# A change to a kernel

A Trainium2 kernel in raw Bass. Each change is traced through the code before it is run; then its result is given, and at the end why.

## The inputs

From the reference program:

~~~python
D_MODEL = 1024
BATCH = 1
SEQ = 1024
DEPTH = 1
CTX_LEN = 256
GRID_W = 64
GDN_HEADS = 4
GDN_DK = 128
GDN_DV = 128
GDN_CONV = 5
GDN_CHUNK = 64
DIFF_HEADS = 4
DIFF_DK = 64
DIFF_DV = 2 * DIFF_DK
Q_BLOCK = 128
ROPE_THETA = 10000.0
D_MIX = GDN_HEADS * GDN_DV + DIFF_HEADS * DIFF_DV
GDN_QK = GDN_HEADS * GDN_DK
GDN_QKV = 2 * GDN_QK + GDN_HEADS * GDN_DV
GDN_Z = GDN_HEADS * GDN_DV
GDN_GATES = 2 * GDN_HEADS
GDN_COLS = GDN_QKV + GDN_Z + 2 * GDN_GATES
DIFF_QK = DIFF_HEADS * 2 * DIFF_DK
DIFF_COLS = 2 * DIFF_QK + DIFF_HEADS * DIFF_DV
IN_COLS = GDN_COLS + DIFF_COLS
MOE_GROUPS = 4
EXPERTS_PER_GROUP = 8
N_EXPERTS = MOE_GROUPS * EXPERTS_PER_GROUP
TOPK_IN_GROUP = 2
D_EXPERT = 512
EXPERT_BLOCK = 128
LN_EPS = 1e-5
NORM_EPS = 1e-6
kernel_name = 'hybrid_gdn_diffattn_hmoe_block'
~~~

The reference program's inputs, by name, type and shape:

~~~text
x: float32 [1, 1024, 1024]
c: float32 [1, 1024]
ctx: float32 [1, 256, 1024]
c_ctx: float32 [1024]
w_ada: float32 [1, 1024, 6144]
b_ada: float32 [1, 6144]
w_in: float32 [1, 1024, 3600]
conv_w: float32 [1, 5, 1536]
gdn_a_log: float32 [1, 2, 4]
gdn_dt_bias: float32 [1, 2, 4]
gdn_norm_w: float32 [1, 128]
diff_lambda: float32 [1, 4, 64]
diff_norm_w: float32 [1, 128]
w_out: float32 [1, 1024, 1024]
ln1_g: float32 [1, 1024]
ln1_b: float32 [1, 1024]
w_router_group: float32 [1, 1024, 4]
b_router_group: float32 [1, 4]
w_router_expert: float32 [1, 1024, 32]
b_router_expert: float32 [1, 32]
w_expert_gate: float32 [1, 32, 1024, 512]
w_expert_up: float32 [1, 32, 1024, 512]
w_expert_down: float32 [1, 32, 512, 1024]
ln2_g: float32 [1, 1024]
ln2_b: float32 [1, 1024]
~~~

## The kernel

This version passes the check below. Parts that the changes do not touch are left out, as marked.

~~~python
import math
from contextlib import ExitStack, contextmanager
import numpy as np
import concourse.bass as bass
from concourse import mybir
F32 = mybir.dt.float32
I32 = mybir.dt.int32
F32R = mybir.dt.float32r
ALU = mybir.AluOpType
ACT = mybir.ActivationFunctionType
AX = mybir.AxisListType.X
P = 128
D = 1024
KD = D // P
SEQ, CTX = 1024, 256
TL, TC = SEQ // P, CTX // P
TT = TL + TC
TOK = SEQ + CTX
# ... lines 19 to 21 left out
NC = 512
CONV = 5
NMOD = 6 * D
NG, NE, EG = 4, 32, 8
DE = 512
SUB = 32
SUBS = P // SUB
QUADS = 2 * SEQ // P + NE // SUBS
BLOCKS = QUADS * SUBS
RANKS = BLOCKS + 4
PLAN_EXPERT, PLAN_QUADS, PLAN_EXPERTS, PLAN_BLOCKS = 0, NE, NE + 1, NE + 2
PLAN = PLAN_BLOCKS + 1
# ... lines 34 to 39 stand in the diff
LN_EPS, NORM_EPS = 1e-5, 1e-6
LAM_INIT = 0.8 - 0.6 * math.exp(0.0)
GDN_GATES_AT = 4 * HD
DIFF_AT = GDN_GATES_AT + 16
TAIL_AT = [DIFF_AT + HD, DIFF_AT, DIFF_AT + 2 * HD, 3 * HD]
BIG = 1.0e30
GATE_KINDS = 5
G_DECAY, G_NEGC, G_EGC, G_ETOT, G_TAIL = range(GATE_KINDS)
LEVELS32 = 5
class Link:
    def __init__(self, eng, sem):
        self.eng, self.sem, self.base, self.n = eng, sem, 0, 0
# ... lines 52 to 66 left out
class Machine:
    def __init__(self, nc, dram):
        self.nc, self.dram = nc, dram
        self.top, self.limit = 16512, 229312
        self.high = 229312 - 4 * (H * TOK + TT * HD + TT * 16)
        self.psum = nc.alloc_psum_tensor("psum", [P, 8 * NC], F32)
        self.keep = {}
    def sb(self, name, shape, dt=F32):
        size = 4 * int(np.prod(shape[1:]))
        t = self.nc.alloc_sbuf_tensor_at(name, shape, dt, offset=self.top)
        self.top += -(-size // 32) * 32
        assert self.top <= self.limit, f"{name} ends at {self.top}"
        return t
    def bank(self, b, n=NC, at=0):
        return self.psum[:, b * NC + at:b * NC + at + n]
    def sem(self, name, lasting=False):
        s = self.nc.alloc_semaphore(name)
        if not lasting:
            self.phase_sems.append(s)
        return s
    def scratch(self, name, shape, dt=F32):
        self.dram[name] = self.nc.dram_tensor(name, shape, dt, kind="Internal").ap()
        return self.dram[name]
def split_product(nc, out, x, w, first, final):
    for n, (a, b) in enumerate(((x[0], w[0]), (x[1], w[0]), (x[0], w[1]))):
        last = nc.tensor.matmul(out, a, b, start=(first and n == 0), stop=(final and n == 2))
    return last
def one(ap, i):
    return ap[bass.ds(i, 1)]
# ... lines 96 to 99 left out
def layer_norm_stats(nc, dve, link, st, mv, src, plain=False):
    for c in range(2):
        last = nc.vector.bn_stats(st[:, c, :], src[:, c * NC:(c + 1) * NC])
    link(last, plain=plain)
# ... lines 104 to 107 left out
class Modulation:
    def __init__(self, m, g, bank, ring, part):
        self.m, self.g, self.bank, self.ring, self.part = m, g, bank, ring, part
        self.loaded = [m.sem(f"ada_loaded{g}_{u}") for u in range(len(ring))]
        self.product, self.kept, self.turned, self.cols_kept = (
            m.sem(f"ada_{n}{g}") for n in ("product", "kept", "turned", "cols_kept"))
        self.w = m.dram["w_ada"].rearrange("(k p) (g n) -> g k p n", p=P, n=GW)
    def load(self, sp, k):
        u, n = k % len(self.ring), k // len(self.ring)
        if n:
            sp.wait_ge(self.product, k - len(self.ring) + 1)
        sp.dma_start(self.ring[u][:, :], self.w[self.g, k]).then_inc(self.loaded[u], 16)
    def multiply(self, pe, k):
        m, u, n = self.m, k % len(self.ring), k // len(self.ring)
        pe.wait_ge(self.loaded[u], 16 * n + 16)
# ... lines 123 to 130 left out
    def turn(self, pe, chunks, banks):
        m = self.m
        pe.wait_ge(self.kept, 1)
        for j in range(4):
            for c in chunks:
                at = 32 * c
                last = m.nc.tensor.matmul(m.bank(banks[c], 2, 2 * j), self.part[at:at + 32, j * P:(j + 1) * P],
                                          m.keep["ident"][at:at + 32, at:at + 2], start=True, stop=True, tile_position=(at, 0))
        last.then_inc(self.turned, 1)
    def keep_columns(self, dve, chunks, banks, first):
        m, modT = self.m, self.m.keep["modT"]
        dve.wait_ge(self.turned, 1)
        for n, c in enumerate(chunks):
            j = first + 4 * n
            last = m.nc.vector.tensor_copy(modT[:, j:j + 4, :], m.bank(banks[c], 8).rearrange("p (j r) -> p j r", r=2))
        last.then_inc(self.cols_kept, 1)
    def scale_columns(self, dve, scale):
        dve.wait_ge(self.cols_kept, 1)
        here = self.m.keep["modT"][:, scale * KD:(scale + 1) * KD, :]
        return self.m.nc.vector.tensor_scalar(here, here, 1.0, None, ALU.add)
def normed_input(m):
    nc, d = m.nc, m.dram
    mask = m.sb("mask", [P, 7, P])
    m.spare = {"masks": (m.top - 4 * 6 * P, m.top)}
    modT = m.sb("modT", [P, 5 * KD, 2])
# ... lines 156 to 158 left out
    m.keep.update(mask=mask, modT=modT, ident=mask[:, 0, :], ones=mask[:, 1, :], tri=[mask[:, 2, :], mask[:, 3, :]],
                  before=mask[:, 4, :], neg=[mask[:, 5, :], mask[:, 6, :]])
    m.keep.update(small=small, eps_ln=small[:, 68:69], eps_norm=small[:, 69:70])
    ident = m.keep["ident"]
    m.scratch("mod_rows", [6, D])
# ... lines 164 to 186 left out
    loaded = [m.sem(f"x_loaded{u}") for u in range(TT)]
# ... lines 188 to 199 left out
    with nc.Block() as block:
        @block.sync
        def _(sp):
            def load(t):
                sp.dma_start(xt[t][:, :], x[t]).then_inc(loaded[t], 16)
            load(0)
            sp.dma_start(craw[:, :, :], d["c_cols"].rearrange("p (k r) -> p k r", r=2)).then_inc(c_loaded, 16)
            sp.dma_start(small[:, :], d["small"]).then_inc(small_loaded, 16)
            load(1)
            sp.dma_start(mask[:, :, :], d["masks"].rearrange("p (s n) -> p s n", n=P)).then_inc(small_loaded, 16)
            for t in range(2, 7):
                load(t)
            for k in range(KD):
                if k < 3:
                    load(7 + k)
                ada.load(sp, k)
# ... lines 216 to 223 left out
        def _(act):
            def deviation(t):
                act.wait_ge(stats, t + 1)
                nc.scalar.activation(sd[t][:, :], mv[t][:, 1:2], ACT.Sqrt, bias=m.keep["eps_ln"]).then_inc(std, 1)
            def norm(t):
                act.wait_ge(shifted, t + 1)
                nc.scalar.activation(xt[t][:, :], xt[t][:, :], ACT.Identity, scale=sd[t][:, :], bias=nb[t][:, :]).then_inc(normed, 1)
# ... lines 231 to 233 left out
            def modulate(k, dst):
                for r, here in STREAMS:
                    last = nc.scalar.activation(dst[:, here], hT[:, k, here], ACT.Identity,
                                                scale=modT[:, KD + k, r:r + 1], bias=modT[:, k, r:r + 1])
# ... lines 238 to 256 left out
        def _(pe):
            def turn(t):
# ... lines 259 to 262 left out
                for k in range(KD):
                    last = nc.tensor.transpose(turned_x(t, k < LOW_K)[:, k % LOW_K, :], xt[t][:, k * P:(k + 1) * P], ident)
# ... lines 265 to 285 left out
        def _(dve):
            link = Link(dve, own)
            def measure(t):
                dve.wait_ge(loaded[t], 16)
# ... lines 290 to 298 left out
            def modulate(k):
                if k >= 2:
                    dve.wait_ge(rested, k - 1)
                for r, here in STREAMS:
                    last = nc.vector.tensor_scalar(h[k % 2][:, here], hT[:, k, here],
                                                   modT[:, KD + k, r:r + 1], modT[:, k, r:r + 1], ALU.mult, ALU.add)
# ... lines 305 to 323 left out
            for k in range(KD):
                if k in BY_ACT:
                    dve.wait_ge(by_act, BY_ACT.index(k) + 1)
                    src = made[k]
                else:
                    modulate(k)
                    src = h[k % 2]
                dve.wait_ge(headed, k + 1)
                nc.vector.tensor_tensor(hT_rest[:, k, :], src[:, :], hT_head[:, k, :], ALU.subtract).then_inc(rested, 1)
# ... lines 333 to 341 left out
def load_head(m, sp, c):
    if c == 0:
        sp.dma_start(m.keep["cw"][:, :], m.dram["conv_cols"]).then_inc(m.keep["cw_loaded"], 16)
    sp.dma_start(m.keep["wm"][c % 2][:, :, :], m.dram["w_in"][:, c * P:(c + 1) * P].rearrange("(k p) n -> p k n", p=P)
                 ).then_inc(m.keep["wm_loaded"][c % 2], 16)
def load_tail(m, sp, g):
    at, loaded = TAIL_AT[g], m.keep["wt_loaded"][g % 2]
    sp.dma_start(m.keep["wt"][g % 2][:, :, 0:NC], m.dram["w_in"][:, at:at + NC].rearrange("(k p) n -> p k n", p=P)).then_inc(loaded, 16)
    if TAIL_AT[g] == DIFF_AT + 2 * HD:
        gates = m.dram["w_in"][:, GDN_GATES_AT:DIFF_AT].rearrange("(k p) n -> p k n", p=P)
        sp.dma_start(m.keep["wt"][g % 2][:, :, NC:], gates).then_inc(loaded, 16)
# ... lines 353 to 355 left out
def delta_inputs(m):
    nc, d, ident, hT_head, hT_rest = (m.nc, m.dram, m.keep["ident"], m.keep["hT_head"], m.keep["hT_rest"])
# ... lines 358 to 378 left out
    raw = [m.sb(f"raw{u}", [P, TT, P]) for u in range(2)]
# ... lines 380 to 392 left out
    QK = 2 * H
# ... lines 394 to 399 left out
    with nc.Block() as block:
# ... lines 401 to 409 left out
        def _(pool):
# ... lines 411 to 414 left out
            for c in range(PARTS):
                u, h = c % 2, c % H
                if c >= H:
                    pool.wait_ge(normed if c < QK else kept, c + 1)
                    src = nrm[u] if c < QK else raw[u]
                    dst = d["k" if c < QK else "v"][:, :, h * P:(h + 1) * P].rearrange("t p n -> p t n")
                    pool.dma_start(dst, src[:, :, :]).then_inc(tok_stored[u], 16)
# ... lines 422 to 428 left out
        def _(pe):
# ... lines 430 to 439 left out
            def turn(c):
                pe.wait_ge(silued, c + 1)
                pe.wait_ge(kept, c)
                for t in range(tiles(c)):
                    at = t * P + (gap if t >= TL else 0)
                    last = nc.tensor.transpose(m.psum[:, 3 * NC + t * P:3 * NC + (t + 1) * P],
                                               act_out[c % 2][:, at:at + P], ident)
                last.then_inc(turned, 1)
            def turn_back(c):
                pe.wait_ge(normed, c + 1)
                for g, t0 in enumerate(range(0, tiles(c), 4)):
# ... lines 451 to 453 left out
                    for t in range(t0, min(t0 + 4, tiles(c))):
                        last = nc.tensor.transpose(m.bank(6 + n % 2, P, (t - t0) * P), nrm[c % 2][:, t, :], ident)
# ... lines 456 to 477 left out
        def _(act):
            for c in range(PARTS + 1):
# ... lines 480 to 485 left out
                if c < PARTS:
# ... lines 487 to 490 left out
                    if c >= H or c < 2:
                        src = m.psum[:, SEQ:TOK] if c >= H else hT_head[:, 0, SEQ:TOK]
                        nc.scalar.activation(padded[u][:, 2 * gap + SEQ:2 * gap + TOK], src, ACT.Copy)
# ... lines 494 to 509 left out
                if c:
# ... lines 511 to 517 left out
                    nc.scalar.activation(raw[u][:, 0:n, :], m.psum[:, 3 * NC:3 * NC + n * P].rearrange("p (t n) -> p t n", n=P),
                                         ACT.Copy).then_inc(kept, 1)
                    if b < QK:
                        act.wait_ge(summed, b + 1)
                        nc.scalar.activation(sd[:, :], ssq[:, :], ACT.Sqrt, bias=m.keep["eps_norm"]).then_inc(rooted, 1)
        @block.vector
        def _(dve):
# ... lines 525 to 534 left out
            for c in range(PARTS):
# ... lines 536 to 555 left out
                if 1 <= c <= QK:
# ... lines 557 to 563 left out
                    link(nc.vector.tensor_tensor(nrm[u][:, 0:n, :], raw[u][:, 0:n, :], raw[u][:, 0:n, :], ALU.mult))
# ... lines 565 to 573 left out
                    nc.vector.tensor_tensor(nrm[u][:, 0:n, :], raw[u][:, 0:n, :], sd[:, 0:n].unsqueeze(2).to_broadcast([P, n, P]),
                                            ALU.mult).then_inc(normed, 1)
    m.top = top
def token_inputs(m):
    nc, d, ident = m.nc, m.dram, m.keep["ident"]
# ... lines 579 to 602 left out
    g_loaded, g_own, folded, softened, gated, sums, rows_kept, rows_stored_, tailed, exped, exped_e, decayed = (
        m.sem("dg_" + n) for n in ("loaded", "own", "folded", "softened", "gated", "sums", "rows_kept", "rows_stored", "tailed", "exped",
                                   "exped_e", "decayed"))
    K, Q, V, Z = range(4)
    PREPARE = 3
    items = [(g, t) for g in range(4) for t in (FIRST_TILES if g == K else range(TT if g == V else TL))]
    ends = [sum(g <= e for g, _ in items) for e in range(4)]
    turning = ends[Q]
    small_loaded = m.sem("d_small_loaded")
    read, roped, turned, turned_kept = (m.sem("d_" + n) for n in ("read", "roped", "turned", "turned_kept"))
    proj, headed, split = (m.keep["d_" + n] for n in ("proj", "headed", "split"))
    kept, stored = m.sem("d_kept"), m.sem("d_stored")
    at = m.high + 4 * H * TOK
    wa = [nc.alloc_sbuf_tensor_at(f"wa_late{u}", [P, GW], F32, offset=at + 4 * GW * u) for u in range(2)]
    parts = [nc.alloc_sbuf_tensor_at("ada_part_late0", [P, PIECE], F32, offset=at + 4 * 2 * GW),
# ... lines 618 to 623 stand in the diff
    own = m.sem("d_dve_link")
    stores = [(Q, t) for t in range(TL)] + [(Z, t) for t in range(TL)]
    def gate(k, r):
        return gates[:, :, :].rearrange("p t (k r h) -> p t k r h", k=2, r=2)[:, :, k, r, :]
    def span(g):
        return NC + 16 * (g == V)
    def right_bank(n):
        return m.bank((4, 7)[n % 2], NC + 16 - LEFT)
    def in_turn(before, item, after):
        for n, (g, t) in enumerate(items):
            if n == PREPARE + (ends[g - 1] if g else 0) and g + 1 < 4:
                before(g + 1)
            item(n, g, t)
            if 0 <= n - 2 < turning:
                after(n - 2, *items[n - 2])
    with nc.Block() as block:
        @block.sync
        def _(sp):
            sp.dma_start(rope[:, :, :, :], d["rope"].rearrange("(t p) (f n) -> p t f n", p=P, f=2)).then_inc(small_loaded, 16)
            sp.dma_start(rg[:, :, :, :], d["rep_gates"].rearrange("p (w r h) -> p w r h", w=2, r=2)).then_inc(g_loaded, 16)
            def store(n):
                g, t = stores[n]
                if g == Q:
                    sp.wait_ge(turned_kept, ends[K] + t + 1)
# ... lines 648 to 662 stand in the diff
                store(n)
            sp.wait_ge(proj, ends[Q])
            load_tail(m, sp, Z)
            sp.wait_ge(roped, turning)
# ... lines 667 to 673 stand in the diff
                    ahead.load_k(sp, r, s)
            sp.dma_start(ahead.compact[:, :, :], d["compact"].rearrange("p (s n) -> p s n", n=P // 4)).then_inc(ahead.compact_loaded, 16)
            for n in range(TL, 2 * TL):
                store(n)
                if n == TL + 4:
                    sp.wait_ge(rows_kept, 1)
                    sp.dma_start(d["gc_rows"].rearrange("r q n -> q r n"), rows[:, :, :]).then_inc(rows_stored_, 16)
                elif n == TL + 5:
                    sp.wait_ge(rows_stored_, 16)
                    for s in range(2):
                        for r in range(2):
                            ahead.load_row(sp, r, s)
# ... lines 686 to 691 stand in the diff
                for k in range(KD):
                    if part is ada[1] and k < 2:
                        pool.wait_ge(ada[0].product, KD - 1 + k)
                    part.load(pool, k)
            for r in range(2):
                ahead.mask_row(pool, r, 0)
        @block.tensor
        def _(pe):
            def product_in_two(n, x, w, first, final):
                for i, (a, b) in enumerate(((x[0], w[0]), (x[1], w[0]), (x[0], w[1]))):
                    for out, part in ((m.bank(n % 3, LEFT), b[:, 0:LEFT]), (right_bank(n), b[:, LEFT:])):
# ... lines 703 to 741 left out
            def turn(n, g, t):
# ... lines 743 to 745 left out
                for h in range(H):
                    last = nc.tensor.transpose(m.bank(5 + n % 2, P, h * P), rc[:, h * P:(h + 1) * P], ident)
# ... lines 748 to 752 left out
        def _(act):
# ... lines 754 to 765 left out
            def item(n, g, t):
# ... lines 767 to 771 left out
                if g == V and t == 8:
                    act.wait_ge(ada[0].turned, 1)
                    act.wait_ge(rows_stored[0], 32)
                if g == V and t == 9:
                    act.wait_ge(ada[1].turned, 1)
                    act.wait_ge(rows_stored[1], 32)
# ... lines 778 to 789 left out
            def soften():
# ... lines 791 to 795 left out
                nc.scalar.activation(ge[:, :, :, :, :], ge[:, :, :, :, :], ACT.Ln, bias=1.0).then_inc(softened, 1)
# ... lines 797 to 804 left out
            def keep_turned(n, g, t):
                act.wait_ge(turned, n + 1)
                src = m.bank(5 + n % 2)
                if g == K:
                    dst, src = dkT[:, :, t * P:(t + 1) * P], src.rearrange("p (h n) -> p h n", h=H)
                else:
                    free_stage()
                    dst = stage[:, :]
                nc.scalar.activation(dst, src, ACT.Copy).then_inc(turned_kept, 1)
# ... lines 814 to 818 left out
        def _(dve):
# ... lines 820 to 862 left out
            def step_gates():
# ... lines 864 to 867 left out
                for k, dst in ((0, gx[:, B]), (1, gx[:, A])):
                    cp(dst[:, 0, TC:TT, :], gate(k, 0)[:, 0:TL, :])
                    cp(dst[:, 0, 0:TC, :], gate(k, 0)[:, TL:TT, :])
                    for s in range(TT):
                        last = cp(dst[:, 1, s, :], gate(k, 1)[:, TT - 1 - s, :])
# ... lines 873 to 908 left out
class DeltaAhead:
# ... lines 910 to 925 left out
    def load_row(self, sp, r, s):
        row = self.m.dram["gc_rows"][r, s * H:(s + 1) * H, :].rearrange("h n -> (h n)").unsqueeze(0).to_broadcast([P, HD])
        sp.dma_start(self.rowb[r][s % 2][:, :, :].rearrange("p h n -> p (h n)"), row).then_inc(self.row_loaded[r][s % 2], 16)
    def load_k(self, sp, r, s):
        here = slice(self.tile(r, s) * P, (self.tile(r, s) + 1) * P)
        sp.dma_start(self.kT[r][s % 3][:, :, :], self.m.dram["kT"][:, :, here].rearrange("h p n -> p h n")
# ... lines 932 to 936 left out
    def decay(self, act, r, s):
        self.pool_row.wait(act, "RM", r, s)
        for h in range(H):
            last = self.m.nc.scalar.activation(self.dec[r][:, h, :], self.rowb[r][s % 2][:, h, :], ACT.Exp,
                                               bias=self.m.keep["G"][:, r, s, G_DECAY, h:h + 1])
        self.act_front.done(last, "dec", r, s)
def delta_rule(m):
    nc, d = m.nc, m.dram
# ... lines 945 to 1022 left out
    with nc.Block() as block:
        @block.sync
        def _(sp):
# ... lines 1026 to 1029 left out
            def load_kq(r, s):
# ... lines 1031 to 1034 left out
                for src, dst in ((d["kT"], kT), (d["qT"], qT))[:1 + with_out(s)]:
                    sp.dma_start(dst[r][s % 3][:, :, :], src[:, :, here].rearrange("h p n -> p h n")).then_inc(kq_loaded[r][s % 3], 16)
            def load_v(r, s):
                ago(dve_scan, sp, "R", r, s, 2)
                src = d["v"][tile(r, s)].rearrange("p (h n) -> p h n", h=H)
                sp.dma_start(vt[r][s % 2][:, :, :], src).then_inc(v_loaded[r][s % 2], 16)
            def load_k(r, s):
                ago(pe_scan, sp, "KV", r, s, 2)
                src = d["k"][tile(r, s)].rearrange("p (h n) -> p h n", h=H)
                sp.dma_start(kt[r][s % 2][:, :, :], src).then_inc(k_loaded[r][s % 2], 16)
# ... lines 1045 to 1241 left out
        def _(act):
            def copy(dst, src, scale=1.0):
                return nc.scalar.activation(dst, src, ACT.Copy, scale=scale)
# ... lines 1245 to 1302 left out
        def _(dve):
# ... lines 1304 to 1310 left out
            def turned(dst, src):
                return nc.vector.transpose(dst[:, :, :].rearrange("p h n -> p (h n)"), src[:, :, :].rearrange("p h n -> p (h n)"))
# ... lines 1313 to 1435 left out
class HeadOutputs:
    def __init__(self, m):
# ... lines 1438 to 1445 left out
        self.loaded = [m.sem(f"g_loaded{u}", lasting=True) for u in range(2)]
# ... lines 1447 to 1450 left out
    def load(self, sp, t):
        d, u = self.m.dram, t % 2
        if t >= 2:
            sp.wait_ge(self.kept, t - 1)
        for dst, src in ((self.of[u][:, :], d["o"][0, t + TC]), (self.orv[u][:, :], d["o"][1, TT - 1 - t]), (self.z[u][:, :], d["z"][t]),
                         (self.Y[u][:, H:, :].rearrange("p h n -> p (h n)"), d["od"][t])):
            sp.dma_start(dst, src).then_inc(self.loaded[u], 16)
    def first_heads(self, t):
        return self.Y[t % 2][:, 0:H, :].rearrange("p h n -> p (h n)")
    def join(self, dve, t):
        u = t % 2
        dve.wait_ge(self.loaded[u], 64 * (t // 2) + 64)
# ... lines 1463 to 1470 left out
    def root(self, act, t):
        ms = self.ms[t % 2][:, :]
        act.wait_ge(self.summed, t + 1)
        self.m.nc.scalar.activation(ms, ms, ACT.Sqrt, bias=self.m.keep["eps_norm"], scale=1.0 / P).then_inc(self.rooted, 1)
# ... lines 1475 to 1484 left out
    def turn(self, pe, t):
# ... lines 1486 to 1490 left out
        for k in range(KD):
            last = m.nc.tensor.transpose(m.psum[:, k * P:(k + 1) * P], self.Y[t % 2][:, k, :], m.keep["ident"])
        last.then_inc(self.turned, 1)
    def keep(self, act, t):
        act.wait_ge(self.turned, t + 1)
        for g in range(2):
            last = self.m.nc.scalar.activation(self.yT[t % 2][:, g * H:(g + 1) * H, :].rearrange("p k n -> p (k n)"), self.m.bank(g),
                                               ACT.Copy, scale=self.m.keep["nw"][:, g:g + 1])
# ... lines 1499 to 1506 left out
def attention(m):
    nc, d, ident = m.nc, m.dram, m.keep["ident"]
# ... lines 1509 to 1514 left out
    m.after = m.top
# ... lines 1516 to 1524 left out
    SC = float(DK) ** -0.5
# ... lines 1526 to 1556 left out
    with nc.Block() as block:
        @block.sync
        def _(sp):
            sp.dma_start(lamr[:, :, :], d["rep_lambda"].rearrange("p (a n) -> p a n", n=DK)).then_inc(lam_loaded, 16)
            def load(t):
                sp.wait_ge(scored[0], H * (t - 1))
                sp.wait_ge(scored[1], H * (t - 1))
                sp.dma_start(qT[t % 2][:, :, :], d["dqT"][t].rearrange("p (h n) -> p h n", h=H)).then_inc(q_loaded[t % 2], 16)
# ... lines 1565 to 1569 left out
            for dst, src in ((nw[:, :], d["norm_cols"]),
                             (rep_mod[:, :], d["mod_rows"][2:3, :].to_broadcast([P, D])),
                             (w_out[:, :, :], d["w_out"].rearrange("(k p) n -> p k n", p=P))):
                sp.dma_start(dst, src).then_inc(w_loaded, 16)
            for t in range(TL):
                if t + 2 < TL:
                    load(t + 2)
                store(t)
                if 2 <= t < 4:
                    sp.wait_ge(stored[t - 2], 16)
                    outputs.load(sp, t - 2)
# ... lines 1581 to 1589 left out
        def _(pe):
# ... lines 1591 to 1606 left out
            def turn(n, g):
# ... lines 1608 to 1613 left out
                for t in range(t0, t0 + w):
                    last = nc.tensor.transpose(m.bank(6, P, (t - t0) * P), A[n % 2][:, t * P:(t + 1) * P], ident)
# ... lines 1616 to 1646 left out
        def _(act):
            def exp(n, c, a, z, part, done):
                act.wait_ge(maxed[c], n + 1)
                nc.scalar.activation(E[n % 2][c][:, a:z], scores(c, a, z), ACT.Exp, bias=mx[n % 2][c][:, 2:3],
                                     scale=SC, accum_out=rs[n % 2][c][:, part:part + 1]).then_inc(done, 1)
# ... lines 1652 to 1749 left out
def mixed_output(m):
    nc, d, ident, modT = m.nc, m.dram, m.keep["ident"], m.keep["modT"]
    raw = m.keep["raw"] = {"hidden": nc.alloc_sbuf_tensor_at("raw_hidden", [P, SLOTS, 2, KD, DE], F32, offset=COLD)}
# ... lines 1753 to 1779 left out
    with nc.Block() as block:
        @block.sync
        def _(sp):
# ... lines 1783 to 1797 left out
            for t in range(TL):
                if t + 2 < TL:
                    outputs.load(sp, t + 2)
# ... lines 1801 to 1812 left out
        def _(act):
            def deviation(w, t):
                act.wait_ge(stats[w], t + 1)
                nc.scalar.activation(sd[w][t % 2][:, :], mv[w][t % 2][:, 1:2], ACT.Sqrt, bias=m.keep["eps_ln"]).then_inc(std[w], 1)
            def keep_x(t):
# ... lines 1818 to 1820 left out
                for k in range(KD if t < TL - 1 else KD // 2):
                    if t == TL - 2 and k == 3:
                        deviation(0, TL - 1)
                    last = nc.scalar.activation(h2T[t % 2][:, k, :], m.bank(4 + k // 4)[:, k % 4 * P:(k % 4 + 1) * P], ACT.Identity,
                                                scale=modT[:, 4 * KD + k, 0:1], bias=modT[:, 3 * KD + k, 0:1])
                last.then_inc(x_kept, 1)
            def norm_again(t):
# ... lines 1828 to 1832 left out
                nc.scalar.activation(xn[u][:, :], x1[u][:, :], ACT.Identity, scale=sd[1][u][:, :], bias=nb[u][:, :]).then_inc(x_normed, 1)
# ... lines 1834 to 1836 left out
            def gate(t):
# ... lines 1838 to 1840 left out
            gate(2)
            outputs.keep(act, 1)
            for t in range(TL):
# ... lines 1844 to 1850 left out
                gate(t + 3)
# ... lines 1852 to 1856 left out
        def _(dve):
# ... lines 1858 to 1914 left out
            for k in range(KD // 2, KD):
                last = nc.vector.tensor_scalar(h2T[(TL - 1) % 2][:, k, :], m.bank(4 + k // 4)[:, k % 4 * P:(k % 4 + 1) * P],
                                               modT[:, 4 * KD + k, 0:1], modT[:, 3 * KD + k, 0:1], ALU.mult, ALU.add)
            last.then_inc(x_half_kept, 1)
        @block.tensor
        def _(pe):
# ... lines 1921 to 1932 left out
            def turn_x(t):
# ... lines 1934 to 1936 left out
                for k in range(KD):
                    last = nc.tensor.transpose(m.psum[:, 4 * NC + k * P:4 * NC + (k + 1) * P], xn[t % 2][:, k * P:(k + 1) * P], ident)
# ... lines 1939 to 1958 left out
                    turn_x(t - 1)
            route(TL - 2)
            turn_x(TL - 1)
            route(TL - 1)
    m.top, m.limit = m.after, HOT
def slot_of(place):
    return (place + 1) % SLOTS
def expert_loader(m, sp, place, u, copied=None):
    plan, raw, loaded = m.keep["plan"], m.keep["raw"], m.keep["raw_loaded"]
    e = sp.value_load(plan[0:1, bass.ds(place + PLAN_EXPERT, 1)], min_val=0, max_val=NE - 1)
    h = slot_of(u)
# ... lines 1970 to 1980 stand in the diff
        load("down", raw["down"][:, u % 2, :, :], loaded["down"][u % 2])
    return hidden, down
KE = DE // P
LONG = 8
def routing(m, block):
    nc, d, small = m.nc, m.dram, m.keep["small"]
    choice = m.keep["choice"]
    gate = m.keep["gate"] = m.sb("gate", [P, 2, TL])
    row = m.keep["row"] = m.sb("row", [P, 2, TL], I32)
    m.after_rows = m.top
    plan = m.keep["plan"] = m.sb("plan", [P, PLAN], I32)
    ranks = m.keep["ranks"] = m.sb("ranks", [P, RANKS], I32)
    tok = m.keep["tok"] = m.sb("tok", [P, QUADS + 2], I32)
# ... lines 1994 to 1999 stand in the diff
    routed = m.keep["routed"] = m.sem("r_routed")
    raw["down"] = m.sb("raw_down", [P, 2, DE // P, D])
    m.keep["now"] = {"hidden": m.sb("now_hidden", [P, 2, KD, DE]), "down": m.sb("now_down", [P, DE // P, D])}
    top = m.top
    ids, eg = m.keep["ids"], choice.eg
    N = NE
    sums_of = m.sb("r_sums_of", [P, 2, P], F32R)
    v = {n: m.sb("r_" + n, [P, TL]) for n in "gsum e2 den".split()}
    total, x, nblk, some, key, pos, ends, base = (m.sb("r_" + n, [P, NE]) for n in "total x nblk some key pos ends base".split())
    own_col = m.sb("r_own_col", [P, NE])
    key_col, pos_col, nblk_col, used, last_, planf = (m.sb("r_" + n, [P, 1]) for n in "key_col pos_col nblk_col used last planf".split())
# ... lines 2011 to 2021 left out
    part_of, in_part = m.sb("r_part_of", [P, PICKS]), m.sb("r_in_part", [P, PICKS])
    part_hot, row_hot = m.sb("r_part_hot", [P, PICKS, QUADS], F32R), m.sb("r_row_hot", [P, PICKS, P], F32R)
    is_part = m.sb("r_is_part", [P, PICKS, QUADS])
    dve_did, act_did, rounded, counted, chosen, keyed, sorted_, placed_, based = (
        m.sem("r_" + n) for n in "dve act rounded counted chosen keyed sorted placed based".split())
    ordered, order_turned, planned, listed, turned, picked, token_summed, token_ready = (
        m.sem("r_" + n) for n in "ordered order_turned planned listed turned picked token_summed token_ready".split())
    lowered = m.sem("r_lowered")
    EXACT = 12582912.0
    @block.sync
    def _(sp):
# ... lines 2033 to 2038 stand in the diff
                part()
    @block.gpsimd
    def _(pool):
        pool.wait_ge(token_ready, 1)
        for u in range(2):
            pool.indirect_dma_start(out=xg[u][:, :], out_offset=None, in_=d["xn2"],
                                    in_offset=bass.IndirectOffsetOnAxis(ap=tok[:, u:u + 1], axis=0)).then_inc(gathered[u], 16)
    @block.vector
    def _(dve):
        link = Link(dve, dve_did)
        tt, ts, red = nc.vector.tensor_tensor, nc.vector.tensor_scalar, nc.vector.tensor_reduce
        stt, cp = nc.vector.scalar_tensor_tensor, nc.vector.tensor_copy
        number = small[:, COUNT:COUNT + NE]
        identity = m.keep["ident"][:, 0:NE]
        def nearest(dst, src, scale, shift):
            link(ts(x_of(dst), src, scale, shift, ALU.mult, ALU.add))
            link(ts(x_of(dst), x_of(dst), EXACT, None, ALU.add))
            link(ts(dst, x_of(dst), -EXACT, None, ALU.add))
        def x_of(dst):
            return x[:, 0:dst.shape[-1]]
        def column(dst, values):
            link(tt(own_col[:, :], values, identity, ALU.mult))
            link(red(dst, own_col[:, :], AX, ALU.add))
# ... lines 2062 to 2128 left out
        link(ts(planf[:, :], planf[:, :], 1.0 / SUBS, None, ALU.mult))
# ... lines 2130 to 2139 left out
        link(nc.vector.reciprocal(gate[:, 0, :], v["den"][:, :]))
        link(tt(gate[:, 1, :], gate[:, 0, :], v["e2"][:, :], ALU.mult))
# ... lines 2142 to 2153 left out
    def _(pe):
        ones, before = sums_of[:, 0, :], sums_of[:, 1, :]
# ... lines 2156 to 2165 left out
        nc.tensor.matmul(m.psum[0:1, 6 * NC:6 * NC + P], lists[:, 0:1], m.keep["ident"], start=True, stop=True).then_inc(order_turned, 1)
# ... lines 2167 to 2172 left out
        nc.tensor.matmul(m.psum[0:1, 5 * NC:5 * NC + P], lists[:, 1:2], m.keep["ident"], start=True, stop=True).then_inc(turned, 1)
# ... lines 2174 to 2178 left out
def experts(m, block):
    nc, d, ident, modT, plan, ranks, tok = (m.nc, m.dram, *(m.keep[n] for n in ("ident", "modT", "plan", "ranks", "tok")))
    raw, loads = m.keep["raw"], m.keep["raw_loaded"]
# ... lines 2182 to 2184 left out
    rep_ln = m.keep["late_ln"] = nc.alloc_sbuf_tensor_at("j_rep_ln", [P, 2, D], F32, offset=COLD + 4 * D * TL)
    early = m.keep["early"] = m.sem("j_early", lasting=True)
    WIDE = D // SUBS
    U2 = range(2)
    now = m.keep["now"]
    xg, gathered = m.keep["xg"], m.keep["gathered"]
    yo = [m.sb(f"i_y{u}", [P, SUBS, WIDE]) for u in U2]
    assert m.top <= COLD
    m.top, m.limit = m.spare["masks"]
    hs = m.sb("i_silu", [P, P])
    hh = [m.sb(f"i_h{u}", [P, P]) for u in U2]
    hT = [m.sb(f"i_hT{u}", [P, P]) for u in U2]
# ... lines 2197 to 2203 stand in the diff
    all_stored = m.sem("i_all_stored")
    nothing_ready, nothing_stored = m.sem("i_nothing_ready"), m.sem("i_nothing_stored")
    stored = [m.sem(f"i_stored{u}") for u in U2]
    x_turned = [m.sem(f"i_x_turned{u}") for u in U2]
    x_kept = [m.sem(f"i_x_kept{u}") for u in U2]
    silued, mixed, h_turned, y_kept = (m.sem("i_" + n) for n in ("silued", "mixed", "h_turned", "y_kept"))
    ybt = d["yb"].rearrange("(q s p) (j n) -> q j p s n", s=SUBS, p=SUB, j=SUBS)
    ybq = d["yb"].rearrange("(q p) n -> q p n", p=P)
    LOW = 2 * SEQ // P
    X_PARTS = ((0, 3), (3, 6), (6, 8), (8, 8))
    def blocks(eng, start=None, block=None, end=None):
        nb = eng.value_load(plan[0:1, PLAN_BLOCKS:], min_val=LOW * SUBS, max_val=BLOCKS)
# ... lines 2216 to 2218 left out
        with ExitStack() as deeper:
            for q in range(QUADS):
                if q >= LOW:
                    deeper.enter_context(eng.If(nb > q * SUBS))
                run(start, q, q // 2, q % 2)
                with ExitStack() as inner:
                    for s in range(SUBS if block else 0):
                        if q >= LOW and s:
                            inner.enter_context(eng.If(nb > q * SUBS + s))
                        block(q, q // 2, q % 2, s)
                run(end, q, q // 2, q % 2)
        return nb
    def place_of(eng, b):
        return eng.value_load(ranks[0:1, b:b + 1], min_val=0, max_val=NE - 1)
    def third(value):
        return (value * 43) >> 7
    def wait_down_loaded(eng, place):
        eng.wait_ge(loads["down"][0], ((place >> 1) + 1) * 16)
        eng.wait_ge(loads["down"][1], (((place + 1) >> 1) + 1) * 16)
    def down_slot(place, k):
# ... lines 2239 to 2244 stand in the diff
        return ap.rearrange("p w (b j x) -> p j w b x", j=SUBS, x=SUB)[:, j]
    def hidden_bank(s):
        return m.bank(2 + s % 2, 2 * P)
    def down_bank(s):
        return m.bank(5 + s % 2, WIDE)
    @block.sync
    def _(sp):
        sp.wait_ge(routed, 1)
        experts_ = sp.value_load(plan[0:1, PLAN_EXPERTS:PLAN_EXPERTS + 1], min_val=2, max_val=NE)
        nq = sp.value_load(plan[0:1, PLAN_QUADS:PLAN_QUADS + 1], min_val=LOW, max_val=QUADS)
        def follow(place, u):
# ... lines 2256 to 2264 left out
        sp.wait_ge(copied["hidden"], experts_ * KD)
# ... lines 2266 to 2269 left out
        with sp.Fori(0, QUADS - LOW) as j:
            with sp.If(nq < j + LOW + 1):
                sp.dma_start(flat(one(ybq, j + LOW)).rearrange("p (k n) -> p k n", k=KD), nothing[:, :].unsqueeze(1).to_broadcast([P, KD, D // KD])).then_inc(nothing_stored, 16)
# ... lines 2273 to 2277 left out
    def _(pool):
        def gather(q, i, u):
            pool.wait_ge(x_turned[u], i)
            pool.indirect_dma_start(out=xg[u][:, :], out_offset=None, in_=d["xn2"],
                                    in_offset=bass.IndirectOffsetOnAxis(ap=tok[:, q:q + 1], axis=0)).then_inc(gathered[u], 16)
        pool.wait_ge(routed, 1)
        nc.gpsimd.memset(nothing[:, :], 0.0).then_inc(nothing_ready, 1)
        blocks(pool, start=lambda q, i, u: gather(q + 2, i + 1, u))
    @block.tensor
    def _(pe):
        def turn_x(i, u):
# ... lines 2289 to 2295 stand in the diff
            for k in ks:
                for j in range(SUBS):
                    last = nc.tensor.matmul(by_blocks(hidden_bank(s)[j * SUB:(j + 1) * SUB, :]), xm[u][:, k, s * SUB:(s + 1) * SUB],
                                            columns_of(now["hidden"][:, :, k, :], j), start=(k == 0), stop=(k == KD - 1),
                                            tile_position=(0, j * SUB))
                last.then_inc(used["hidden"], 1)
        def down(b, s, place):
            pe.wait_ge(h_turned, b + 1)
            if b >= 1:
                pe.wait_ge(y_kept, b - 1)
            pe.wait_ge(copied["down"], place * KE + KE)
            for k in range(KE):
                for j in range(SUBS):
# ... lines 2309 to 2312 left out
        def body(q, i, u, s):
            b = q * SUBS + s
            here, after = place_of(pe, b), place_of(pe, b + 1)
            v, r = (u, s + 1) if s + 1 < SUBS else (1 - u, 0)
# ... lines 2317 to 2319 left out
            hidden(b + 1, v, r, after, range(KD // 2))
            hidden(b + 1, v, r, after, range(KD // 2, KD))
# ... lines 2322 to 2324 left out
        first = place_of(pe, 0)
        for k in range(KD):
            if k < KD - 1:
                pe.wait_ge(first_kept, k + 1)
            else:
                pe.wait_ge(x_kept[0], 1)
            hidden(0, 0, 0, first, range(k, k + 1))
        blocks(pe, lambda q, i, u: turn_x(i + u, 1 - u), body)
    @block.scalar
    def _(act):
        def shape(i, u, ks):
            if ks[0] == 0:
# ... lines 2337 to 2343 stand in the diff
                last.then_inc(x_kept[u], 1)
        def gate(b, s):
            act.wait_ge(used["hidden"], b * KD + KD)
            act.wait_ge(mixed, b)
            nc.scalar.activation(hs[:, :], hidden_bank(s)[:, 0:P], ACT.Silu).then_inc(silued, 1)
        def copy_down(place, b):
            wait_down_loaded(act, place)
            for k in range(KE):
                act.wait_ge(used["down"], b * KE + k + 1)
                nc.scalar.activation(now["down"][:, k, :], down_slot(place, k), ACT.Copy).then_inc(copied["down"], 1)
        def body(q, i, u, s):
            b = q * SUBS + s
            here, after = place_of(act, b), place_of(act, b + 1)
            if X_PARTS[s][0] < X_PARTS[s][1]:
                shape(i + u, 1 - u, X_PARTS[s])
            gate(b + 1, (s + 1) % SUBS)
            with act.If(here < after):
                copy_down(here + 1, b)
            if q >= LOW or s == SUBS - 1:
                act.wait_ge(y_kept, b + 1)
        def store(q, i, u):
            for j in range(SUBS):
# ... lines 2366 to 2371 stand in the diff
            nc.scalar.activation(now["down"][:, k, :], raw["down"][:, 0, k, :], ACT.Copy).then_inc(copied["down"], 1)
        gate(0, 0)
        nq = (blocks(act, block=body, end=store) + (SUBS - 1)) >> 2
        act.wait_ge(stored[0], ((nq + 1) >> 1) * (16 * SUBS))
        act.wait_ge(stored[1], (nq >> 1) * (16 * SUBS))
        act.sem_inc(all_stored, 1)
    @block.vector
    def _(dve):
        def copy_hidden(at, counts, b):
            for first in range(SLOTS):
                dve.wait_ge(loads["hidden"][slot_of(first)], counts[first])
            loaded = raw["hidden"][:, bass.ds(at, 1), :, :, :].rearrange("p a w k n -> p (a w) k n")
            for k in range(KD):
                dve.wait_ge(used["hidden"], b * KD + k + 1)
                nc.vector.tensor_copy(now["hidden"][:, :, k, :], loaded[:, :, k, :]).then_inc(copied["hidden"], 1)
# ... lines 2387 to 2390 left out
        def keep_y(b, i, u, s):
            dve.wait_ge(used["down"], b * KE + KE)
            if s == 0:
                dve.wait_ge(stored[u], 16 * SUBS * i)
            nc.vector.tensor_tensor(yo[u][:, s, :], down_bank(s), rep_g[:, :], ALU.mult).then_inc(y_kept, 1)
# ... lines 2396 to 2398 left out
            dve.wait_ge(mixed, b + 1)
            if b >= 2:
                dve.wait_ge(used["down"], (b - 1) * KE)
            nc.vector.transpose(hT[s % 2][:, :], hh[s % 2][:, :]).then_inc(h_turned, 1)
        def body(q, i, u, s):
            b = q * SUBS + s
            if q > LOW and s == 0:
                ahead[:] = [place_of(dve, b + 1), look(b + 2)]
            after, (later, at, counts) = ahead
            with dve.If(after < later):
                copy_hidden(at, counts, b + 1)
            ahead[:] = [later, look(b + 3)]
# ... lines 2411 to 2417 stand in the diff
        for k in range(KD):
            nc.vector.tensor_copy(now["hidden"][:, :, k, :], raw["hidden"][:, slot_of(0), :, k, :]).then_inc(copied["hidden"], 1)
        here, (after, at, counts) = place_of(dve, 0), look(1)
        with dve.If(here < after):
            copy_hidden(at, counts, 0)
        ahead = [after, look(2)]
        mix(0, 0)
        blocks(dve, block=body)
    m.top = top
def combine(m):
    nc, d, gate, row, ident = m.nc, m.dram, m.keep["gate"], m.keep["row"], m.keep["ident"]
    x1, rep_ln, early = m.keep["x1"], m.keep["late_ln"], m.keep["early"]
# ... lines 2430 to 2445 left out
    with nc.Block() as block:
# ... lines 2447 to 2487 left out
        def _(dve):
            link = Link(dve, own)
            tt, stt = nc.vector.tensor_tensor, nc.vector.scalar_tensor_tensor
            nc.vector.tensor_scalar(by_alpha[:, :], ident, ALPHA, None, ALU.mult)
            tt(by_gate[:, :, :, :].rearrange("p j t n -> p (j t) n"), ident.unsqueeze(1).to_broadcast([P, 2 * TL, P]),
               gate[:, :, :].rearrange("p j t -> p (j t)").unsqueeze(2).to_broadcast([P, 2 * TL, P]), ALU.mult).then_inc(diagonal, 1)
# ... lines 2494 to 2516 left out
        def _(act):
            def deviation(t):
                act.wait_ge(stats, t + 1)
                nc.scalar.activation(sd[t][:, :], mv[t][:, 1:2], ACT.Sqrt, bias=m.keep["eps_ln"]).then_inc(std, 1)
            def scale(t):
                act.wait_ge(inverted, t + 1)
                act.wait_ge(centred, t + 1)
                nc.scalar.activation(acc[t][:, :], acc[t][:, :], ACT.Identity, scale=sd[t][:, :]).then_inc(scaled, 1)
            for t in range(TL):
                deviation(t)
                if t in BY_POOL:
                    scale(t)
def program(nc, dram):
    m = Machine(nc, dram)
# ... lines 2531 to 2568 left out
def kernel(x, c, ctx, c_ctx, w_ada, b_ada, w_in, conv_w, gdn_a_log, gdn_dt_bias, gdn_norm_w,
# ... lines 2570 to 2594 left out
    dram = {}
    for name, a in arrays.items():
        a = arrays[name] = np.ascontiguousarray(a)
        dram[name] = nc.dram_tensor("in_" + name, a.shape, mybir.dt.from_np(a.dtype), kind="ExternalInput").ap()
    dram["out"] = nc.dram_tensor("out", (SEQ, D), F32, kind="ExternalOutput").ap()
    program(nc, dram)
    r = run(nc, [{"in_" + k: a for k, a in arrays.items()}], core_ids=[0])
    return r.results[0]["out"].reshape(1, SEQ, D)
~~~

## The check

Each version is built for the chip and then run in the instruction-level simulator with its race detector on. The run must end, and the outputs must be finite and agree with the reference within bounds. A version can fail by a data race, a semaphore race, a deadlock, NaN or inf, wrong values, a read of memory that it has not written, or a refusal by the build. The simulator fills memory that was never written with NaN and refuses most reads of bytes that still belong to an earlier tile. The race detector takes semaphore waits and drains, with what follows from them, as order. Queue order serves between TensorE's matmuls and transposes, except in the row-tile case below; on another engine it does not order a compute instruction's write after an earlier compute instruction's read, whatever the distance. It also counts as data races, when nothing orders them, two engines on one PSUM bank and 32-partition quadrant, reads included; two matmuls from different row tiles of one tiling mode into one bank and quadrant; and two Pool instructions in which different Q7 cores both read or both write the same 16 partitions, the cores being counted from each operand's start partition. A wait on an engine's compute instruction covers its earlier compute instructions. Most reads of SBUF or PSUM bytes last written under another tensor's name are refused, padding included.

## Change 1, to the kernel above

~~~diff
--- before.py
+++ after.py
@@ -34,6 +34,7 @@
 COUNT = 96
 SMALL = COUNT + P
 SLOTS = 3
+RUN = 8
 HOT = 229312 - 4 * 4 * KD * DE
 COLD = HOT - 4 * 2 * KD * DE
 ALPHA = 2.0 ** 0.25
@@ -618,6 +619,7 @@
              nc.alloc_sbuf_tensor_at("ada_part_late1", [P, PIECE], F32, offset=at + 4 * (2 * GW + PIECE))]
     ada = [Modulation(m, g + 1, 3, wa, parts[g]) for g in range(2)]
     bias_loaded = [m.sem(f"ada_bias_loaded{g}") for g in range(2)]
+    expert_rows_stored = m.sem("ada_expert_rows_stored")
     rows_stored, scaled = [m.sem(f"ada_rows_stored{g}") for g in range(2)], m.sem("ada_scaled")
     ADA_ITEMS = [[3, 3, 4, 5, 5, 6, 7, 8], [*range(10, 18)]]
     SHIFTS, SCALES = {2: 7, 3: 4}, {0: 5, 1: 6}
@@ -648,15 +650,16 @@
                 else:
                     sp.wait_ge(kept, TT + t + 1)
                 sp.dma_start(d["dqT" if g == Q else "z"][t], stage[:, :]).then_inc(stored, 16)
-            def store_rows(g, chunks, to):
+            def store_rows(g, chunks, to, done):
                 sp.wait_ge(ada[g].kept, 1)
                 for n, c in enumerate(chunks):
                     sp.dma_start(d["mod_rows"][to:to + 1, n * PIECE:(n + 1) * PIECE], parts[g][32 * c:32 * c + 1, :]
-                                 ).then_inc(rows_stored[g], 16)
+                                 ).then_inc(done, 16)
             def load_bias(g):
                 sp.dma_start(parts[g][:, :], d["b_rows"][:, (g + 1) * PIECE:(g + 2) * PIECE]).then_inc(bias_loaded[g], 16)
             load_bias(0)
-            store_rows(0, (0, 1), 2)
+            store_rows(0, (0, 1), 2, rows_stored[0])
+            store_rows(0, (2, 3), 3, expert_rows_stored)
             sp.wait_ge(proj, ends[K])
             load_tail(m, sp, V)
             for n in range(TL - 2):
@@ -667,7 +670,8 @@
             load_bias(1)
             for n in range(TL - 2, TL):
                 store(n)
-            store_rows(1, (2, 3), 5)
+            store_rows(1, (0, 1), 4, expert_rows_stored)
+            store_rows(1, (2, 3), 5, rows_stored[1])
             sp.wait_ge(proj, ends[V])
             for s in range(2):
                 for r in range(2):
@@ -686,6 +690,7 @@
             for g in range(2):
                 sp.wait_ge(rows_stored[g], 32)
             sp.wait_ge(stored, 16 * 2 * TL)
+            sp.wait_ge(expert_rows_stored, 64)
         @block.gpsimd
         def _(pool):
             for part in ada:
@@ -1970,11 +1975,14 @@
     def load(n, dst, done):
         src = m.dram[f"w_{n}"].rearrange("e (k p) n -> e p k n", p=P)
         sp.dma_start(dst, one(src, e).rearrange("e p k n -> (e p) k n")).then_inc(done, 16)
+    def load_runs(n, dst, done):
+        src = m.dram[f"w_{n}"].rearrange("e (a p r) n -> e p a (r n)", p=P, r=RUN)
+        sp.dma_start(dst.rearrange("p (a r) n -> p a (r n)", r=RUN), one(src, e).rearrange("e p a n -> (e p) a n")).then_inc(done, 16)
     def hidden():
         if copied and place is not SLOTS - 1:
             sp.wait_ge(copied["hidden"], (place - (SLOTS - 1)) * KD)
-        load("gate", raw["hidden"][:, h, 0, :, :], loaded["hidden"][h])
-        load("up", raw["hidden"][:, h, 1, :, :], loaded["hidden"][h])
+        load_runs("gate", raw["hidden"][:, h, 0, :, :], loaded["hidden"][h])
+        load_runs("up", raw["hidden"][:, h, 1, :, :], loaded["hidden"][h])
     def down():
         if copied:
             sp.wait_ge(copied["down"], (place - 1) * KE)
@@ -1994,6 +2002,7 @@
     raw = m.keep["raw"]
     m.keep["raw_loaded"] = {n: [m.sem(f"w_{n}_loaded{u}", lasting=True) for u in range(k)] for n, k in (("hidden", SLOTS), ("down", 2))}
     rep_g = m.keep["rep_g"] = m.sb("rep_g", [P, D // SUBS])
+    run_mod = m.keep["run_mod"] = m.sb("run_mod", [P, 2, KD])
     xg = m.keep["xg"] = [m.sb(f"i_x{u}", [P, D]) for u in range(2)]
     gathered = m.keep["gathered"] = [m.sem(f"i_gathered{u}", lasting=True) for u in range(2)]
     gate_loaded = m.keep["gate_loaded"] = m.sem("r_gate_loaded")
@@ -2033,6 +2042,9 @@
         for j in range(SUBS):
             here = d["mod_rows"][5:6, j * (D // SUBS):(j + 1) * (D // SUBS)]
             sp.dma_start(rep_g[j * SUB:(j + 1) * SUB, :], here.to_broadcast([SUB, D // SUBS])).then_inc(gate_loaded, 16)
+        for w in range(2):
+            sp.dma_start(run_mod[:, w, :].rearrange("p (a r) -> p a r", r=RUN),
+                         d["mod_rows"][3 + w].rearrange("(a p r) -> p a r", p=P, r=RUN)).then_inc(gate_loaded, 16)
         sp.wait_ge(planned, 1)
         for place in range(2):
             for part in expert_loader(m, sp, place, place):
@@ -2197,7 +2209,7 @@
     nothing = m.sb("i_nothing", [P, D // KD])
     m.top, m.limit = m.spare["choice"]
     xm = [m.sb(f"i_xm{u}", [P, KD, P]) for u in U2]
-    rep_g = m.keep["rep_g"]
+    rep_g, run_mod, mod_ready = m.keep["rep_g"], m.keep["run_mod"], m.sem("i_mod_ready")
     routed, gate_loaded, first_kept = m.keep["routed"], m.keep["gate_loaded"], m.sem("i_first_kept")
     copied = {n: m.sem(f"i_{n}_copied") for n in now}
     used = {n: m.sem(f"i_{n}_used") for n in now}
@@ -2239,6 +2251,8 @@
         return raw["down"][:, bass.ds(place & 1, 1), k, :].rearrange("p a n -> p (a n)")
     def hidden_slot(place):
         return nc.s_assert_within(place + 1 - third(place + 1) * SLOTS, 0, SLOTS - 1)
+    def run_columns(x, k):
+        return x[:, :].rearrange("t (a p r) -> t a r p", p=P, r=RUN)[:, k // RUN, k % RUN, :]
     def by_blocks(ap):
         return ap.rearrange("p (w b x) -> p w b x", w=2, x=SUB)
     def columns_of(ap, j):
@@ -2289,7 +2303,7 @@
             pe.wait_ge(gathered[u], 16 * i + 16)
             pe.wait_ge(x_kept[1 - u], i + u)
             for k in range(KD):
-                last = nc.tensor.transpose(m.bank(k // 4)[:, k % 4 * P:(k % 4 + 1) * P], xg[u][:, k * P:(k + 1) * P], ident)
+                last = nc.tensor.transpose(m.bank(k // 4)[:, k % 4 * P:(k % 4 + 1) * P], run_columns(xg[u], k), ident)
             last.then_inc(x_turned[u], 1)
         def hidden(b, u, s, place, ks):
             pe.wait_ge(copied["hidden"], place * KD + ks[-1] + 1)
@@ -2337,7 +2351,7 @@
                 act.wait_ge(x_turned[u], i + 1)
             for k in range(*ks):
                 last = nc.scalar.activation(xm[u][:, k, :], m.bank(k // 4)[:, k % 4 * P:(k % 4 + 1) * P], ACT.Identity,
-                                            scale=modT[:, 4 * KD + k, 0:1], bias=modT[:, 3 * KD + k, 0:1])
+                                            scale=run_mod[:, 1, k:k + 1], bias=run_mod[:, 0, k:k + 1])
                 if i == 0 and u == 0 and k < KD - 1:
                     last.then_inc(first_kept, 1)
             if ks[1] == KD:
@@ -2366,6 +2380,7 @@
                 act.dma_start(ybt[q, j], yo[u][j * SUB:(j + 1) * SUB, :, :]).then_inc(stored[u], 16)
         act.wait_ge(routed, 1)
         act.sem_inc(loads["down"][1], 16)
+        act.wait_ge(mod_ready, 1)
         shape(0, 0, (0, KD))
         act.wait_ge(loads["down"][0], 16)
         for k in range(KE):
@@ -2411,7 +2426,8 @@
             mix(b + 1, (s + 1) % SUBS)
             keep_y(b, i, u, s)
         dve.wait_ge(routed, 1)
-        dve.wait_ge(gate_loaded, 16 * SUBS)
+        dve.wait_ge(gate_loaded, 16 * (SUBS + 2))
+        nc.vector.tensor_scalar(run_mod[:, 1, :], run_mod[:, 1, :], 1.0, None, ALU.add).then_inc(mod_ready, 1)
         for first in range(1, SLOTS):
             dve.sem_inc(loads["hidden"][slot_of(first)], 32)
         dve.wait_ge(loads["hidden"][slot_of(0)], 32)
~~~

### Trace

1. The hunks, in order.
 - Constant `RUN = 8`.
 - New semaphore `expert_rows_stored` in `token_inputs`.
 - `store_rows` gains `done`. Two new calls store chunks (2, 3) of `parts[0]` to `mod_rows` row 3 and chunks (0, 1) of `parts[1]` to row 4, both counted on `expert_rows_stored`.
 - A closing wait `expert_rows_stored, 64` on SP.
 - `load_runs` for the gate and up weights into `raw["hidden"]`.
 - New tile `run_mod` [P, 2, 8], with two DMAs counted on `gate_loaded`.
 - `mod_ready`, and `run_columns` as the input of the transposes in `turn_x`.
 - `shape` takes scale and bias from `run_mod`. ACT waits on `mod_ready`.
 - DVE waits for `16 * (SUBS + 2)` and adds 1 to `run_mod[:, 1, :]`.

2. Weight layout. D = 1024 = a·128·8, so a = 1. Partition p receives rows 8p..8p+7, each of 512 floats, as one run of 4096 floats. The destination [P, 8, 512] viewed as "p a (r n)" is [P, 1, 4096]. The source after `one(src, e)` is [1, 128, 1, 4096], then [128, 1, 4096]. Shapes agree. Chunk k on partition p is row 8p+k. Each load is still one DMA of 16, so 32 per slot stands.

3. Do the activations match that order? `run_columns(x, k)` takes a = 0 and r = k: elements 8p+k, 128 columns at a step of 8. For k = 0 these are 0, 8, ..., 1016; for k = 3, 3, 11, ..., 1019; for k = 7, 7, ..., 1023, inside D. The partition dimension is untouched, so the operand is a legal TensorE read. After the transpose, PSUM partition p holds element 8p+k, which meets weight row 8p+k. The contraction is a permuted sum over all 1024 rows. Closed.

4. Modulation values. `w_ada` has 6144 columns, and `part` uses four chunks of `PIECE` per group with two pieces per row of D, so PIECE = 512 and GW = 2048. `Modulation(m, g + 1, ...)` makes `parts[0]` rows 2 and 3, and `parts[1]` rows 4 and 5. Chunks 2, 3 of group 0 are thus row 3 (the shift that `modT[:, 3 * KD + k]` held), and chunks 0, 1 of group 1 are row 4 (the scale). `run_mod[:, w, r]` reads element 8p+r of row 3+w. `shape` uses index 1 as scale after the added 1.0 and index 0 as bias. Values agree, and stream 0 is partition 32c. Closed.

5. Order around `run_mod`. The SP increments on `gate_loaded` total 4·16 + 2·16 = 96, and DVE waits for 96. The in-place add then increments `mod_ready`, and ACT waits for 1 before `shape(0, 0, (0, KD))`. ACT's read of the shift row is covered too, since DVE had waited for both loads. `act.sem_inc(loads["down"][1], 16)` precedes the new wait, and DVE's path to `mod_ready` needs only `routed` and the loads, so no cycle forms. Both bytes written and bytes read carry the name `run_mod`. The tile adds 64 bytes per partition; the total cannot be formed from the printed lines.

6. DRAM rows 3 and 4. Two DMAs each, four in all, give 64, which the closing SP wait names. The later reads in `routing` therefore find them landed. Closed for `mod_rows`.

7. The source of the new stores. `sp.wait_ge(ada[g].kept, 1)` orders them after the writer of `parts[g]`. Who writes those bytes next? `parts[0]` lies at `at + 4 * 2 * GW` = at + 16384, where `at = m.high + 4 * H * TOK`. The reserve in `Machine` is `4 * (H * TOK + TT * HD + TT * 16)`, so `at` is the start of the TT·HD floats, which have the size of the V tiles. One tile is HD = 512 floats, 2048 bytes, and tile 8 begins at 8·2048 = 16384: exactly `parts[0]`. Tile 9 begins at 18432: exactly `parts[1]`. The V tile's declaration and its store are left out, but ACT's guards name the same places:
 `if g == V and t == 8: act.wait_ge(ada[0].turned, 1); act.wait_ge(rows_stored[0], 32)`, and for t == 9 the same with index 1. They stand before the ACT writes that replace the two part tiles: PE's reads end with `turned`, SP's DMA reads with `rows_stored`.

8. Does that guard cover the new reads? Group 0 has four DMA reads of `parts[0]`: chunks 0 and 1 count on `rows_stored[0]` (16, 32), chunks 2 and 3 on `expert_rows_stored` (16, 32). ACT at V, t = 8 passes once `rows_stored[0]` is 32, reached by chunks 0 and 1 alone. The write of V tile 8 spans the partitions, those at 64 and 96 among them, which the chunk 2 and 3 stores read. The only wait on `expert_rows_stored` is SP's at the end, which ACT does not depend on at V, t = 8.

9. Could another chain serve? SP issues `load_tail(m, sp, V)` after the new stores, and V products need that load, so ACT's write follows the issue of the stores. Issue is not completion: the Trainium skill's DMA page says completion is not FIFO per issuing engine, and that the full semaphore increment is the order an author has. No semaphore of the two new reads is waited on before the later write, so the chain through `wt_loaded` does not end them. `ada[0].turned` covers PE's reads only.

10. Group 1. The stores of chunks 0 and 1 are issued before chunks 2 and 3, whose `rows_stored[1]` reaches 32. ACT at t = 9 waits for those 32 only. The earlier issue again gives no completion, so this read of `parts[1]` is open in the same way.

11. Semaphore counts elsewhere: `rows_stored[g]` still receives exactly 32 each, so the SP waits for 32 hold, and nothing mixes with the new stores. No hang arises: SP's added waits on `ada[g].kept` repeat ones already passed or about to be met.

12. Weighing. Layout, values, counts and readiness of `run_mod` all close. The fault is a DMA read of `parts[0]` (and of `parts[1]`) against ACT's overwrite by V tiles 8 and 9, with no wait between. In time the store may finish well before, which would leave values right, but the missing order holds on every schedule. The forecast is a data race in `token_inputs`, met first at V tile 8; the remaining doubt is the left-out ACT store line.

Verdict before the run: it fails with a data race (chance of passing: 10 in 100).

### Result

The version passed the check. It also gave the right result on a Trainium2 chip.

## Why change 1 passed

A near version failed with a semaphore race:

~~~text
SemaphoreRace: Activation (I-3845) waits for semaphore $158 ada_rows_stored0 >= 32, which can be met by SP (I-2353) (incremented it to 16), SP (I-2354) (incremented it to 32) and also by SP (I-2356) (incremented it to 48), SP (I-2357) (incremented it to 64): on hardware the wait may pass after either.
~~~

From that version to this one:

~~~diff
--- before.py
+++ after.py
@@ -620,4 +620,5 @@
     ada = [Modulation(m, g + 1, 3, wa, parts[g]) for g in range(2)]
     bias_loaded = [m.sem(f"ada_bias_loaded{g}") for g in range(2)]
+    expert_rows_stored = m.sem("ada_expert_rows_stored")
     rows_stored, scaled = [m.sem(f"ada_rows_stored{g}") for g in range(2)], m.sem("ada_scaled")
     ADA_ITEMS = [[3, 3, 4, 5, 5, 6, 7, 8], [*range(10, 18)]]
@@ -650,14 +651,14 @@
                     sp.wait_ge(kept, TT + t + 1)
                 sp.dma_start(d["dqT" if g == Q else "z"][t], stage[:, :]).then_inc(stored, 16)
-            def store_rows(g, chunks, to):
+            def store_rows(g, chunks, to, done):
                 sp.wait_ge(ada[g].kept, 1)
                 for n, c in enumerate(chunks):
                     sp.dma_start(d["mod_rows"][to:to + 1, n * PIECE:(n + 1) * PIECE], parts[g][32 * c:32 * c + 1, :]
-                                 ).then_inc(rows_stored[g], 16)
+                                 ).then_inc(done, 16)
             def load_bias(g):
                 sp.dma_start(parts[g][:, :], d["b_rows"][:, (g + 1) * PIECE:(g + 2) * PIECE]).then_inc(bias_loaded[g], 16)
             load_bias(0)
-            store_rows(0, (0, 1), 2)
-            store_rows(0, (2, 3), 3)
+            store_rows(0, (0, 1), 2, rows_stored[0])
+            store_rows(0, (2, 3), 3, expert_rows_stored)
             sp.wait_ge(proj, ends[K])
             load_tail(m, sp, V)
@@ -670,6 +671,6 @@
             for n in range(TL - 2, TL):
                 store(n)
-            store_rows(1, (0, 1), 4)
-            store_rows(1, (2, 3), 5)
+            store_rows(1, (0, 1), 4, expert_rows_stored)
+            store_rows(1, (2, 3), 5, rows_stored[1])
             sp.wait_ge(proj, ends[V])
             for s in range(2):
@@ -688,6 +689,7 @@
                             ahead.load_row(sp, r, s)
             for g in range(2):
-                sp.wait_ge(rows_stored[g], 64)
+                sp.wait_ge(rows_stored[g], 32)
             sp.wait_ge(stored, 16 * 2 * TL)
+            sp.wait_ge(expert_rows_stored, 64)
         @block.gpsimd
         def _(pool):
~~~

The easiest place to break was `parts[g]`: the guard before V tile 8 or 9 waits for `rows_stored[g]` at 32. In the near version all four stores of a group raised it, to 64. The message says Activation's wait on `ada_rows_stored0 >= 32` can be met by either pair. The likely site is the `t == 8` guard. Passing `done`, with `expert_rows_stored` for rows 3 and 4, leaves 32 as that semaphore's full count.

The new reads of `parts[g]` are not named by that wait. What likely closes them in the race detector is a wait for a later DMA of SP's queue, since the check takes semaphore waits, "with what follows from them", as order. For group 0, `load_tail(m, sp, V)` comes later on SP, and V products need it (their wait is left out). For group 1, the `rows_stored[1]` stores come after the expert ones.

For the chip, the Trainium skill's DMA page says that within one queue of one SDMA engine a later completion guarantees that earlier descriptors have finished reading. The 128-partition tail load uses 16 engines, and group 1's stores share one shape and so the same engines. The overwrite needs only finished reads. Completion of the writes to `mod_rows` comes from `sp.wait_ge(expert_rows_stored, 64)`: four DMAs of 16.

The trace in hindsight. Step 9 went wrong. It found the chain through `load_tail(m, sp, V)` and dismissed it with "Issue is not completion". The page's warning that completion is not FIFO concerns SDMA engines that the later DMA does not use; it does not apply to these reads. The hazard here is an SBUF read followed by an overwrite, and the same page guarantees, within one queue of one SDMA engine, that the earlier descriptor has finished reading once a later one completes.

Step 10 repeats the error: `store_rows(1, (0, 1), 4, expert_rows_stored)` precedes the two stores that bring `rows_stored[1]` to 32. Step 12's "the missing order holds on every schedule" falls with both.

The overlap in step 7 (16384 and 18432 bytes) and the counts in step 8 recount correctly. Step 11's "exactly 32 each" is the property that the near version broke, but it was passed over as a detail.

To carry over. When DMA stores out of a reused buffer are added, check that each increment which a guarding semaphore wait does not count is ordered after that wait or after the increments that it counts. Then ask whether the later overwrite needs only the stores' reads finished, since a later completion on the same queue and SDMA engines covers those reads.
